# A change to a kernel

A Trainium2 kernel in raw Bass. Each change is traced through the code before it is run; then its result is given, and at the end why.

## The inputs

From the reference program:

~~~python
D_MODEL = 1024
BATCH = 1
SEQ = 512
DEPTH = 2
DEC_BATCH = 8
DEC_SEQ = 16
PAST_LEN = 512
CHUNK = 64
N_EVEN = (DEPTH + 1) // 2
N_ODD = DEPTH // 2
HEAD_DIM = 64
MIX_WIDTH = D_MODEL
FOX_WIDTH = MIX_WIDTH // 2
FOX_HEADS = FOX_WIDTH // HEAD_DIM
RW_WIDTH = MIX_WIDTH - FOX_WIDTH
RW_HEADS = RW_WIDTH // HEAD_DIM
W_LORA = 64
A_LORA = 64
G_LORA = 128
FOX_COLS = 3 * FOX_WIDTH + FOX_HEADS
RW_OFF_W = 3 * RW_WIDTH
RW_OFF_A = RW_OFF_W + W_LORA
RW_OFF_G = RW_OFF_A + A_LORA
RW_COLS = RW_OFF_G + G_LORA
EVEN_IN = FOX_COLS + RW_COLS
Q_BLOCK = 128
GM_CHUNK = 128
GM_GROUPS = 8
GM_WIDTH = D_MODEL
GM_GDIM = GM_WIDTH // GM_GROUPS
D_FF = 2816
FFN_RES_SCALE = 0.5
RMS_EPS = 1e-6
LN_EPS = 1e-5
GN_EPS = 64e-5
kernel_name = 'fox_rwkv7_gmlp_streaming_step'
~~~

The reference program's inputs, by name, type and shape:

~~~text
x_prompt: float32 [1, 512, 1024]
x_sample: float32 [8, 16, 1024]
cache_fox_k: float32 [1, 8, 512, 8, 64]
cache_fox_v: float32 [1, 8, 512, 8, 64]
cache_fox_logf: float32 [1, 8, 512, 8]
state_rwkv: float32 [1, 8, 8, 64, 64]
state_rwkv_shift: float32 [1, 8, 1, 1792]
norm_g: float32 [2, 6, 1024]
ffn_w_in: float32 [2, 2, 1024, 5632]
ffn_w_out: float32 [2, 2, 2816, 1024]
even_w_in: float32 [1, 1024, 3336]
fox_bf: float32 [1, 8]
rw_mu: float32 [1, 1792]
rw_w0: float32 [1, 512]
rw_w2: float32 [1, 64, 512]
rw_a0: float32 [1, 512]
rw_a2: float32 [1, 64, 512]
rw_g2: float32 [1, 128, 512]
rw_kk: float32 [1, 512]
rw_ka: float32 [1, 512]
rw_rk: float32 [1, 8, 64]
rw_ln_g: float32 [1, 512]
rw_ln_b: float32 [1, 512]
even_w_out: float32 [1, 1024, 1024]
gm_w_in: float32 [1, 1024, 2048]
gm_ln_g: float32 [1, 1024]
gm_ln_b: float32 [1, 1024]
gm_w_s: float32 [1, 8, 128, 128]
gm_b_s: float32 [1, 8, 128]
gm_w_out: float32 [1, 1024, 1024]
~~~

## The kernel

This version passes the check below. Parts that the changes do not touch are left out, as marked.

~~~python
import math
from contextlib import ExitStack
import concourse.bass as bass
from concourse import mybir
F32 = mybir.dt.float32
F32R = mybir.dt.float32r
ALU = mybir.AluOpType
ACT = mybir.ActivationFunctionType
AX = mybir.AxisListType.X
P = 128
D = 1024
KD = D // P
SEQ = 512
NSEQ, NEW = 8, 16
TT = SEQ // P + NSEQ * NEW // P
TOK = TT * P
# ... lines 17 to 20 left out
OUT_N = D // 512
FOXH, HEAD = 8, 64
# ... lines 23 to 27 left out
EVEN_BANKS = (4, 5, 6, 7, 0)
ODD_BANKS = (1, 2, 3, 4, 5)
# ... lines 30 to 43 left out
RW_DVE = {
    "first": """
        thrk pad kkr+ sig_g+ e+ scan+ ka+ kmod+ floor+ rbar+ khat+ p_end+ kk+ abar+ kka+ bhat+ bonus+ gb0+ gb1+ q_first+ q_unit+
    """.split(),
    "prompt": """
        gk0 gk1 lo-- kkr+ sig_g+ tn2 qn2 e+ scan+ yc- tn3 qn3 ka+ kmod+ tn4 qn4 rbar+ khat+ floor+
        tn5 qn5 p_end+ qn6 yn- kk+ abar+ kka+ bhat+ u0 bonus+ gb0+ sadd0 s0 gb1+ u1 q_first+ q_unit+
# ... lines 51 to 58 stand in the diff
    "first": """
        tanh_w+ tanh_g+ kk_sq+ sig_w+ sig_a+ ts0 ts1 p+ p_inv+ gate+ ts2 ts3 log+ inverse+
    """.split(),
    "prompt": """
        tanh_w+ tanh_g+ t_first hi-- b_tok k_tok v_tok a_tok y1a2 y1b2 sig_w+ G y1a3 y1b3 sig_a+
        kk_sq+ gate+ y1a4 y1b4 y_sq- p+ p_inv+ y1a5 y1b5 log+ y_log- y1a6 y1b6 y_inverse- inverse+ W
        u0 y_affine- u1 yt0 yt1
# ... lines 66 to 72 stand in the diff
    "first": """
        lora_wa+ lora_g+ ts0 ts1 norm+ ts2 ts3 bonus+ gram_b+
    """.split(),
    "prompt": """
        q_turn gram_k turn_b turn_k turn_v turn_a y1a2 y1b2 lora_wa+ tn2 qn2 G lora_g+ y1a3 y1b3
        mean- tn3 qn3 y1a4 y1b4 tn4 qn4 y1a5 y1b5 norm+ var- tn5 qn5 y1a6 y1b6 KV0 KV1 qn6 U W bonus+
        WS0 YB0 gram_b+ BU0 YA0 WS1 YB1 BU1 YA1
# ... lines 80 to 86 stand in the diff
    "first": """
        rk+ lt2+
    """.split(),
# ... lines 90 to 107 left out
def before(stage, what):
    total = 0
    for name, counts in STAGES.items():
        if name == stage:
            return total
        total += counts[what]
    raise KeyError(stage)
def build(nc, io):
    ctx = ExitStack()
    with ctx:
        def sb(name, shape, dt=F32):
            return ctx.enter_context(nc.sbuf_tensor(name, shape, dt))
        def sem(name):
            return ctx.enter_context(nc.semaphore(name))
        x = sb("x", [P, TT, D])
        y = sb("y", [P, TT, D])
        act_hi = sb("act_hi", [P, KD, TOK], F32R)
        act_lo = sb("act_lo", [P, KD, TOK], F32R)
# ... lines 126 to 128 left out
        with ExitStack() as states:
            state_raw, streams_state = (states.enter_context(nc.sbuf_tensor(n, [P, 4, NSEQ, HEAD], F32))
# ... lines 131 to 157 left out
        with ExitStack() as even:
            def eb(name, shape, dt=F32):
                return even.enter_context(nc.sbuf_tensor(name, shape, dt))
# ... lines 161 to 164 left out
            with ExitStack() as fox:
                def fb(name, shape, dt=F32):
                    return fox.enter_context(nc.sbuf_tensor(name, shape, dt))
# ... lines 168 to 184 left out
            with ExitStack() as wkv:
                def wb(name, shape, dt=F32):
                    return wkv.enter_context(nc.sbuf_tensor(name, shape, dt))
                rw_const = wb("rw_const", [P, RWC_N - 2 * 512])
                lora_wa, lora_g = wb("lora_wa", [P, 512]), wb("lora_g", [P, 512])
                tanh_w, sig_g = wb("tanh_w", [P, P]), wb("sig_g", [P, P])
# ... lines 191 to 200 stand in the diff
                return odd.enter_context(nc.sbuf_tensor(name, shape, F32))
            u_cols = ob("u_cols", [P, KD, TOK])
            ws, ws_t = ob("ws", [P, KD, P]), ob("ws_t", [P, KD, P])
            ws_new, ws_new_t = ob("ws_new", [P, KD, P]), ob("ws_new_t", [P, KD, P])
# ... lines 205 to 228 left out
        two_heads, eye, stream_rows = (rwc[n] for n in ("two_heads", "eye", "stream_rows"))
# ... lines 230 to 242 left out
        b_tok, k_tok, v_tok, a_tok = (xn_buf[:, 512 * i:512 * i + 512] for i in range(4))
        raw0, raw1 = (pair_raw[i][:, :, :].rearrange("p k c -> p (k c)") for i in range(2))
        G, u_tok, bT, kT = raw0[:, 0:512], raw0[:, 512:1024], raw1[:, 0:512], raw1[:, 512:1024]
        u_state, y_state = t0, t1
        rwflat = rw[:, :, :].rearrange("p i c -> p (i c)")
        state_out = rwflat[:, 0:2048].rearrange("p (j s k) -> p j s k", j=4, s=NSEQ)
        spread_u, spread_v = (rwflat[:, 4096 + 2048 * i:6144 + 2048 * i].rearrange("p (h s v) -> p h s v", h=8, s=4)
                              for i in range(2))
        ps = ctx.enter_context(nc.psum_tensor("ps", [P, 8, 512], F32))
# ... lines 252 to 260 left out
        s_row_raw = [sem("row_raw0"), sem("row_raw1")]
        s_row_hi = sem("row_hi_written")
        s_row_lo = sem("row_lo_written")
        s_row_mm = sem("row_products")
        s_out = sem("outputs_summed")
        s_evict = sem("outputs_read")
# ... lines 267 to 278 left out
        s_store, s_rsp = sem("y_stored"), sem("prompt_state_stored")
# ... lines 280 to 289 left out
        s_rwd, s_rwa, s_rwe, s_rwp = (sem(f"rw_{n}_steps") for n in ("dve", "act", "pe", "pool"))
# ... lines 291 to 295 left out
        s_early, s_ub, s_ug, s_gu = (sem(n) for n in ("early_rows_loaded", "u_times_bias", "u_times_gain", "gain_part"))
# ... lines 297 to 314 left out
        def sp_pair(sp, n, src_of):
            for c in range(2):
                sp.wait_ge(s_pair_lo[c], n + 1)
                sp.dma_start(pair_raw[c][:, :, :], src_of(c)).then_inc(s_pair_raw[c], 16)
# ... lines 319 to 328 stand in the diff
            act.activation(pair_hi[c][:, :, :], pair_raw[c][:, :, :], ACT.Copy).then_inc(s_pair_hi[c], 1)
        def dve_split_pair(dve, c, n):
# ... lines 331 to 333 left out
        def ring(base):
            return 2 if base == before("even_in", 1) else RING
        def act_split_row(act, i, base, half_base):
            n = ring(base)
            raw = early(i, base)
# ... lines 339 to 348 stand in the diff
        def dve_split_row(dve, i, base):
            n = ring(base)
            dve.wait_ge(s_row_hi, base + i + 1)
            raw = early(i, base)
            if raw is None:
                raw = row_raw[i % 2][:, :]
            dve.tensor_tensor(row_lo[i % n][:, :], raw, row_hi[i % n][:, :].bitcast(F32),
                              ALU.subtract).then_inc(s_row_lo, 1)
# ... lines 357 to 386 left out
        def split_ahead(eng, split, n):
            for c in range(2):
                split(eng, c, n)
        def row_products(pe, kt, base, left_hi, left_lo, g, k, t):
            i, bank = g * kt + k, (ODD_BANKS if g % 2 else EVEN_BANKS)[t]
            n = ring(base)
            for w, a in ((row_hi, left_hi), (row_hi, left_lo), (row_lo, left_hi)):
                mm = pe.matmul(ps[:, bank, :], a[:, k, t * P:(t + 1) * P], w[i % n][:, :],
                               start=(k == 0 and w is row_hi and a is left_hi),
                               stop=(k == kt - 1 and w is row_lo))
            if t == TT - 1:
                mm.then_inc(s_row_mm, 1)
            elif k == kt - 1:
                mm.then_inc(s_out, 1)
# ... lines 401 to 409 stand in the diff
                    for t in range(TT):
                        if k == 0 and g % 2 == 0 and t == 0:
                            pe.wait_ge(s_evict, (group_base + g) * TT + 1)
                        if k == 0 and g == 0 and t == TT - 1 and pairs_read is not None:
                            for h in range(2):
                                pe.wait_ge(s_pair_read[h], pairs_read)
                        if k == 0 and g % 2 == 1 and t == 3:
                            pe.wait_ge(s_evict, (group_base + g - 1) * TT + 3)
                        products(g, k, t)
                if by_row < kt:
                    for t in range(TT):
                        for k in range(by_row, kt):
                            if t == 0:
                                pe.wait_ge(s_row_lo, base + g * kt + k + 3)
                            if t >= 2 and k == by_row + 4 and m < NORMS:
                                if t == 2:
                                    pe.wait_ge(s_evict, (group_base + g) * TT + 1)
                                pe_turn(pe, m, t - 2)
                            products(g, k, t)
        def wait_output(eng, g, t, kt, base, group_base):
            if t < TT - 1:
                eng.wait_ge(s_out, (group_base + g) * (TT - 1) + t + 1)
            else:
                eng.wait_ge(s_row_mm, base + (g + 1) * kt)
        def splits_and_outputs(kt, groups, split, evict, last=True, first=0):
# ... lines 435 to 445 left out
        LOAD_AHEAD, SPLIT_AHEAD = 8, 4
        def first_pair_of(stage, c=0):
            n = before(stage, 0) + c * FF_K
            if stage == "even_in":
                src = lambda half: ew_in[:, :, half * P:(half + 1) * P]
            elif stage == "gm_in":
                src = lambda half: gm_in.rearrange("(k p) n -> p k n", p=P)[:, :, half * P:(half + 1) * P]
            else:
                f = int(stage[-1])
                w_in = io["ffn_w_in"][f // 2, f % 2].rearrange("(k p) n -> p k n", p=P)
                src = lambda half: w_in[:, :, c * FF_K * P + half * D_FF:c * FF_K * P + half * D_FF + P]
            return lambda sp: sp_pair(sp, n, src)
# ... lines 458 to 469 left out
        def pe_ffn(pe, f, m, m_next):
            for c in range(FF_CHUNKS):
                n0, r0, _, g0 = ffn_counts(f"ffn{f}", c)
# ... lines 473 to 483 left out
        def act_ffn(act, f, m):
            for c in range(FF_CHUNKS):
                n0, r0, h0, g0 = ffn_counts(f"ffn{f}", c)
# ... lines 487 to 508 left out
        def dve_ffn(dve, f):
            for c in range(FF_CHUNKS):
                n0, r0, h0, g0 = ffn_counts(f"ffn{f}", c)
# ... lines 512 to 534 left out
                def evict(g, t):
                    wait_output(dve, g, t, FF_K, r0, g0)
                    bank = (ODD_BANKS if g % 2 else EVEN_BANKS)[t]
                    dst = y[:, t, g * 512:(g + 1) * 512]
                    if c == 0:
                        dve.tensor_copy(dst, ps[:, bank, :]).then_inc(s_evict, 1)
                    else:
                        dve.wait_ge(s_evict, g0 * TT + 1)
                        dve.tensor_tensor(dst, dst, ps[:, bank, :], ALU.add).then_inc(s_evict, 1)
# ... lines 544 to 546 left out
        def act_norm_halves(act, m, groups):
            act.activation(warm[:, :], eps[:, 0:1], ACT.Sqrt)
            first = 10 * (m - 1)
            for t in range(TT):
                act.wait_ge(s_evict, (groups - 2) * TT + t + 2)
                if first + t:
                    act.wait_ge(s_sq[0], first + t)
                act.activation(squares[0][:, 0:512], y[:, t, 0:512], ACT.Square,
                               accum_out=stat[:, 0, t:t + 1]).then_inc(s_sq[0], 1)
# ... lines 556 to 583 left out
        def act_norm(act, m, scale, groups):
            first = 10 * (m - 1)
# ... lines 586 to 672 left out
        def sp_norm_gains(sp, m):
            layer, i = divmod(m, 3)
            if m:
                pl, pi = divmod(m - 1, 3)
                if m > 1:
                    sp.wait_ge(s_yg[0], 5 * (m - 1))
                    sp.wait_ge(s_yg[1], 5 * (m - 1))
                sp.dma_start(g_post[:, :], io["norm_g"][pl, 2 * pi + 1:2 * pi + 2, :].broadcast_to([P, D]))\
                  .then_inc(s_gpost, 16)
            if m < NORMS:
                if m:
                    sp.wait_ge(s_xn, 5 * m)
                sp.dma_start(g_pre[:, :], io["norm_g"][layer, 2 * i:2 * i + 1, :].broadcast_to([P, D]))\
                  .then_inc(s_gpre, 16)
# ... lines 687 to 1061 left out
        def pe_streams(pe):
# ... lines 1063 to 1087 left out
            def scores(b):
# ... lines 1089 to 1097 left out
                pe.matmul(ps[:, 5, 0:P], sel_all[:, b, :], c_all[:, SEQ:TOK], start=False, stop=False,
                          skip_group_check=True)
                pe.matmul(ps[:, 5, 0:P], ident[:, :], new_mask[:, b, :], start=False, stop=True,
                          skip_group_check=True).then_inc(s_sc2, 1)
# ... lines 1102 to 1226 left out
        def pool_streams(pool):
# ... lines 1228 to 1231 left out
            for h in range(2):
                rows = slice(64 * h, 64 * h + 64)
# ... lines 1234 to 1247 left out
        def head(j, h):
            return slice(P * j + HEAD * h, P * j + HEAD * h + HEAD)
        def part(n):
            return slice(HEAD * n, HEAD * n + HEAD)
# ... lines 1252 to 1257 left out
        def centred(X):
            return (t6, t7) if X == LAST else (yc, ysq)
# ... lines 1260 to 1263 left out
        V, A, E, L = (step_counts(steps) for steps in (RW_DVE, RW_ACT, RW_PE, RW_POOL))
# ... lines 1265 to 1267 left out
            def step(ins, name):
                assert next(names) == name, name
                ins.then_inc(signal, 1)
            return step
        DECAY = 0.5 * math.exp(-0.5)
        LAST = TT - 1
        def sp_rwkv_loads(sp):
# ... lines 1275 to 1280 left out
            sp.dma_start(lora_g[:, :], io["rw_g2"][0]).then_inc(s_rwc, 16)
            for j in range(4):
                for h in range(2):
# ... lines 1284 to 1293 stand in the diff
                else:
# ... lines 1295 to 1300 stand in the diff
            step(act.activation(sig_g[:, :], mixed(X, 13, 14)[:, 0, :], ACT.Tanh, scale=0.5), "tanh_g+")
        def act_kk_square(act, X, step):
            act.wait_ge(s_rwd, V["kkr", X])
            step(act.activation(t7, t6, ACT.Square), "kk_sq+")
        def act_sigmoid(act, X, step, i):
            act.wait_ge(s_rwe, E["lora_wa", X])
# ... lines 1307 to 1316 left out
        def act_gate(act, X, step):
            act.wait_ge(s_rwe, E["lora_g", X])
# ... lines 1319 to 1557 left out
        def pe_var(pe, X, step, bank):
            pe.wait_ge(s_rwa, A["y_sq", X])
            step(pe.matmul(ps[:, bank, :], two_heads, centred(X)[1], start=True, stop=True), "var-")
# ... lines 1561 to 1574 left out
        def pe_chunk(pe, X, step, c):
# ... lines 1576 to 1604 left out
            for src, keys in ((v_tok, gK), (u_tok, gB[X % 2])):
                for j, h, hh in each_head():
                    mm = pe.matmul(ps[part(h), 6 + c, part(j)],
                                   src[part(c), head(j, h)] if src is v_tok else src[part(c), part(hh)],
                                   keys[part(c), hh, 64:128], start=False, stop=(j == 3 and src is u_tok),
                                   skip_group_check=True)
# ... lines 1611 to 1617 left out
        def pe_rwkv_tile(pe, X):
# ... lines 1619 to 1636 left out
            if X:
                pe.wait_ge(s_rwa, A["gate", X + 1])
# ... lines 1639 to 1649 left out
        def pe_rwkv_streams(pe):
# ... lines 1651 to 1653 left out
            pe.wait_ge(s_rwd, V["s1", X - 1])
            pe.wait_ge(s_rwa, A["k_tok", X])
# ... lines 1656 to 1670 left out
            pe.wait_ge(s_rwa, A["ts3", -1])
            pe.wait_ge(s_rwa, A["prompt_state", X])
            pe.wait_ge(s_rwa, A["W", X])
            for q in range(NSEQ):
                for j, h, hh in each_head():
                    at = 4 * 512 + 256 * j + 2 * NEW * q
# ... lines 1677 to 1683 stand in the diff
                for c in range(2):
                    mm = pe.matmul(ps[part(c), h, part(j)], F4(u_state)[part(h), j, part(c)], ident[part(h), part(h)],
                                   start=False, stop=(j == 3), skip_group_check=True)
# ... lines 1687 to 1693 stand in the diff
                        mm = pe.matmul(ps[part(h), 6 + c, part(j)],
                                       src[part(c), head(j, h)] if src is v_tok else src[part(c), part(hh)],
# ... lines 1696 to 1733 stand in the diff
            if X > 1:
                act_y_hi(act, X - 2, step, "hi--")
            for bank, name, dst in ((4, "b", b_tok), (5, "k", k_tok), (6, "v", v_tok), (7, "a", a_tok)):
                act.wait_ge(s_rwe, E[f"turn_{name}", X])
                step(act.activation(dst, ps[:, bank, :], ACT.Copy), f"{name}_tok")
        def act_y1(act, X, step, lv):
            for i, name in enumerate("ab"):
                act.wait_ge(s_rwe, E[f"y1{name}{lv}", X])
                step(act.activation(y1[:, 256 * i:256 * i + 256], ps[:, i, 0:256], ACT.Copy), f"y1{name}{lv}")
        def act_G(act, X, step):
            act.wait_ge(s_rwe, E["G", X])
            step(act.activation(G, ps[:, 7, :], ACT.Copy), "G")
        def act_W(act, X, step):
            act.wait_ge(s_rwe, E["W", X])
            step(act.activation(ar[X % 2][:, :, 0, :].rearrange("p j (c t) -> p c j t", c=2),
                                ps[:, 2:4, 0:256].rearrange("p c (j t) -> p c j t", j=4), ACT.Copy), "W")
        def act_u(act, X, step, c):
            act.wait_ge(s_rwe, E[f"WS{c}", X])
            step(act.activation(u_tok[part(c), 0:256], ps[part(c), 0, 0:256], ACT.Copy), f"u{c}")
        def act_yt(act, X, step, c):
            act.wait_ge(s_rwe, E[f"YA{c}", X])
            if X:
                act.wait_ge(s_rwd, V["yc", X - 1])
            step(act.activation(F4(y_t)[:, :, part(c)], ps[:, 6 + c, 0:256].rearrange("p (j t) -> p j t", j=4), ACT.Copy),
                 f"yt{c}")
        def act_y_square(act, X, step, name):
            act.wait_ge(s_rwd, V["yc", X])
            step(act.activation(centred(X)[1], centred(X)[0], ACT.Square), name)
        def act_y_log(act, X, step, bank, tail):
            act.wait_ge(s_rwe, E["var", X])
            step(act.activation(centred(X)[1], ps[:, bank, :], ACT.Ln, bias=eps[:, 2:3], scale=1 / HEAD), "y_log" + tail)
        def act_y_root(act, X, step, tail):
            act.wait_ge(s_rwa, A["y_log", X])
            step(act.activation(centred(X)[1], centred(X)[1], ACT.Exp, scale=-0.5), "y_inverse" + tail)
        def act_y_affine(act, X, step, name):
            act.wait_ge(s_rwd, V["yn", X])
# ... lines 1770 to 1773 left out
        def act_y_hi(act, X, step, name):
            act.wait_ge(s_rwd, V["y_gate", X])
# ... lines 1776 to 1806 left out
        def act_rwkv_streams(act):
# ... lines 1808 to 1810 left out
            act.wait_ge(s_rwe, E["prompt_state", X])
            step(act.activation(prompt_state[:, :], ps[:, 5, 0:256], ACT.Copy), "prompt_state")
            act_y1(act, X, step, 2)
            act_y1(act, X, step, 3)
# ... lines 1815 to 1838 stand in the diff
            dve.wait_ge(s_rwe, E["gram_b", X])
            step(dve.tensor_tensor(gB[X % 2][:, 4 * h:4 * h + 4, :], F4(ps[:, 2 + h, :]),
                                   same(rwc["tril_s" if X == LAST else "tril_p"], 4), ALU.mult), f"gb{h}+")
# ... lines 1842 to 1846 left out
        def dve_gram_k(dve, X, step):
            dve.wait_ge(s_rwe, E["gram_k", X])
# ... lines 1849 to 1851 left out
        def dve_tn(dve, X, step, lv):
            dve.wait_ge(s_rwe, E[f"tn{lv}", X])
# ... lines 1854 to 1858 left out
        def dve_qn(dve, X, step, lv):
            dve.wait_ge(s_rwe, E[f"qn{lv}", X])
            dve.wait_ge(s_rwd, V["q_unit" if lv == 2 else f"qn{lv - 1}", X])
            step(dve.tensor_tensor(q_inv, q_inv, ps[:, 3, :], ALU.add), f"qn{lv}")
        def dve_yc(dve, X, step, bank, name):
            dve.wait_ge(s_rwe, E["mean", X])
            if 0 < X < LAST:
                dve.wait_ge(s_rwa, A["hi", X - 1])
                dve.wait_ge(s_rwd, V["lo", X - 1])
            step(dve.scalar_tensor_tensor(out=centred(X)[0], in0=ps[:, bank, :], scalar=-1 / HEAD, in1=y_t,
                                          op0=ALU.mult, op1=ALU.add), name)
        def dve_yn(dve, X, step, name):
            dve.wait_ge(s_rwa, A["y_inverse", X])
            dve.wait_ge(s_rwd, V["yc", X])
            step(dve.tensor_tensor(centred(X)[0], centred(X)[0], centred(X)[1], ALU.mult), name)
        def dve_y_bonus(dve, X, step, name):
            dve.wait_ge(s_rwa, A["y_affine", X])
            dve.wait_ge(s_rwd, V["bonus", X])
            step(dve.tensor_tensor(centred(X)[0], centred(X)[0], bonus[X % 3][:, :], ALU.add), name)
        def dve_y_gate(dve, X, step, name):
            dve.wait_ge(s_rwd, V["y_bonus", X])
            step(dve.tensor_tensor(centred(X)[0], centred(X)[0], gate[X % 3][:, :], ALU.mult), name)
        def dve_lo(dve, X, step, name):
            dve.wait_ge(s_rwd, V["y_gate", X])
            dve.wait_ge(s_rwa, A["hi", X])
            step(dve.tensor_tensor(act_lo[:, 4:8, columns_of(X)], F4(centred(X)[0]), act_hi[:, 4:8, columns_of(X)].bitcast(F32),
                                   ALU.subtract), name)
# ... lines 1886 to 1937 left out
        def dve_rwkv_streams(dve):
# ... lines 1939 to 1941 left out
            dve_lo(dve, X - 2, step, "lo--")
            for lv in (2, 3):
                dve_tn(dve, X, step, lv)
# ... lines 1945 to 1989 stand in the diff
            return stream_rows.rearrange("p (o s u) -> p o s u", o=1, u=1).broadcast_to([P, n, 4, HEAD])
        def pool_lt(pool, X, step, lv):
            pool.wait_ge(s_rwd, V["q_unit" if lv == 2 else "gb1", X])
            if lv > 3:
                pool.wait_ge(s_rwe, E[f"y1b{lv - 2}", X])
            if lv == 2 and X:
                pool.wait_ge(s_rwe, E["y1b6", X - 1])
# ... lines 1997 to 2019 left out
        def sp_mixer_out(sp, stage, w, load_next, first=0, last=OUT_N * KD, ahead=LOAD_AHEAD):
            r0 = before(stage, 1)
            for i in range(first, last):
                n, k = i // KD, i % KD
                if i == OUT_N * KD - ahead:
                    load_next(sp)
                sp_row(sp, i, r0, r0 // 2, w[k * P:(k + 1) * P, n * 512:(n + 1) * 512])
        def pe_mixer_out(pe, stage, m, first=0):
            pe_rows(pe, KD, OUT_N, before(stage, 1), before(stage, 2), act_hi, act_lo, lambda k: None, m, first)
        def act_mixer_out(act, stage, m, first=0):
            r0 = before(stage, 1)
            for i in range(first, OUT_N * KD):
                act_split_row(act, i, r0, r0 // 2)
                if i == KD + 3:
                    act_norm_halves(act, m, before(stage, 2) + OUT_N)
                if i == OUT_N * KD - SPLIT_AHEAD:
                    split_ahead(act, act_split_pair, before(stage, 0))
        def dve_mixer_out(dve, stage, first=0):
            r0, g0 = before(stage, 1), before(stage, 2)
            def evict(g, t):
                wait_output(dve, g, t, KD, r0, g0)
                bank = (ODD_BANKS if g % 2 else EVEN_BANKS)[t]
                dve.tensor_copy(y[:, t, g * 512:(g + 1) * 512], ps[:, bank, :]).then_inc(s_evict, 1)
            def split(i):
                dve_split_row(dve, i, r0)
                if i == OUT_N * KD - SPLIT_AHEAD:
                    split_ahead(dve, dve_split_pair, before(stage, 0))
            splits_and_outputs(KD, OUT_N, split, evict, last=False, first=first)
            return lambda t: evict(OUT_N - 1, t)
        N_GPAIR = STAGES["gm_in"][0]
        GROUPS = D // P
        HEAD_ROWS, AHEAD = 5, 7
# ... lines 2052 to 2060 stand in the diff
            sp.wait_ge(s_evict, g0 * TT + 1)
            with sp.Fori(1, N_GPAIR) as j:
                sp_pair(sp, n0 + j, lambda c: w[:, :, bass.ds(j * 256 + c * P, P)])
            sp.dma_start(ws[:, :, :], io["gm_w_s"][0].rearrange("g t s -> t g s")).then_inc(s_gm, 16)
# ... lines 2065 to 2071 left out
            sp.dma_start(ln_g[:, :], io["gm_ln_g"].broadcast_to([P, D])).then_inc(s_gm, 16)
            sp.dma_start(ln_b[:, :], io["gm_ln_b"].broadcast_to([P, D])).then_inc(s_gm, 16)
            for i in range(OUT_N * KD):
# ... lines 2075 to 2082 stand in the diff
            sp.dma_start(io["gv_s"][0].rearrange("s t d -> (s t) d"), v_new).then_inc(s_new_v, 16)
            sp.wait_ge(s_glo, TT)
            first_pair_of("ffn3")(sp)
# ... lines 2086 to 2088 left out
        def pe_gmlp(pe):
            n0, r0, g0 = (before("gm_in", i) for i in range(3))
# ... lines 2091 to 2107 left out
            def prepare(k):
                if k == 0:
                    pe.wait_ge(s_gm, 16 * spatial_loads)
                    turn_spatial(ws, 1, range(GROUPS)).then_inc(s_wt, 1)
                elif k == 1:
                    turn_spatial(ws_new, 3, range(4)).then_inc(s_wt, 1)
# ... lines 2114 to 2173 left out
        def act_gmlp(act):
            n0, r0, g0 = (before("gm_in", i) for i in range(3))
# ... lines 2176 to 2189 left out
            def evict(g, t):
                wait_output(act, g, t, KD, r0, g0)
                act.activation(y[:, t, g * 512:(g + 1) * 512], ps[:, (ODD_BANKS if g % 2 else EVEN_BANKS)[t], :],
                               ACT.Gelu, accum_out=ln_stat[:, g, t:t + 1]).then_inc(s_evict, 1)
# ... lines 2194 to 2209 left out
            def hi(t):
# ... lines 2211 to 2244 left out
        def dve_gmlp(dve):
            n0, r0, g0 = (before("gm_in", i) for i in range(3))
# ... lines 2247 to 2250 left out
            def rows(*which):
                for i in which:
                    dve_split_row(dve, i, r0)
# ... lines 2254 to 2290 left out
            def mean(t):
# ... lines 2292 to 2314 left out
            def lo(t):
# ... lines 2316 to 2348 left out
            dve.tensor_tensor(v_new, v_new, ln_b[:, :], ALU.add).then_inc(s_v_new, 1)
# ... lines 2350 to 2354 left out
        def _(sp):
# ... lines 2356 to 2359 left out
            first_pair_of("ffn0")(sp)
            sp_norm_gains(sp, 1)
            sp_ffn(sp, 0, first_pair_of("even_in"))
# ... lines 2363 to 2372 stand in the diff
            sp_ffn(sp, 1, first_pair_of("ffn2"))
            sp_norm_gains(sp, 4)
            sp_ffn(sp, 2, first_pair_of("gm_in"))
            sp_norm_gains(sp, 5)
# ... lines 2377 to 2388 left out
        def _(pool):
# ... lines 2390 to 2396 left out
            pool.affine_select(out=ident[:, :], in_=ident[:, :], compare_op=ALU.not_equal, fill=1.0,
                               base=0, pattern=[[-1, P]], channel_multiplier=1).then_inc(s_const, 1)
# ... lines 2399 to 2408 left out
            pool.memset(ws_new[:, :, :], 0.0).then_inc(s_ws0, 1)
# ... lines 2410 to 2412 left out
        def _(act):
            act.sem_inc(s_pair_read[0], 1)
# ... lines 2415 to 2419 left out
            act_streams(act)
            act_rwkv_first(act)
# ... lines 2422 to 2430 stand in the diff
            act_ffn(act, 2, 4)
            act_norm(act, 4, 0.5, before("gm_in", 2))
            act_gmlp(act)
            act_mixer_out(act, "gm_out", 5, AHEAD)
# ... lines 2435 to 2439 left out
        def _(dve):
            dve.sem_inc(s_pair_lo[0], 1)
            dve.sem_inc(s_pair_lo[1], 1)
            dve.sem_inc(s_pair_read[1], 1)
            dve.sem_inc(s_hid_lo, 1)
            dve.sem_inc(s_row_lo, 2)
            dve.sem_inc(s_evict, 1)
            dve_first_norm(dve)
            dve_norm(dve, 1, 0.5, dve_ffn(dve, 0))
            dve_even_in(dve)
            dve_prompt(dve)
            dve_streams(dve)
# ... lines 2452 to 2459 stand in the diff
            dve_norm(dve, 5, 1, dve_mixer_out(dve, "gm_out", AHEAD))
            dve.wait_ge(s_new_v, 16)
            dve_norm(dve, 6, 0.5, dve_ffn(dve, 3))
        @block.tensor
        def _(pe):
            pe.sem_inc(s_pair_mm[0], 1)
            pe.sem_inc(s_pair_mm[1], 1)
# ... lines 2467 to 2474 left out
            for X in range(4):
                pe_rwkv_tile(pe, X)
# ... lines 2477 to 2483 stand in the diff
            pe_mixer_out(pe, "gm_out", 5, HEAD_ROWS)
            pe_ffn(pe, 3, 5, 6)
OUTS = {"y_prompt": (1, SEQ, D), "y_sample": (NSEQ, NEW, D), "fk_p": (1, 1, SEQ, FOXH, HEAD),
# ... lines 2487 to 2527 left out
    arrays, io = {}, {}
    for name, a in given.items():
        arrays[f"in_{name}_dram"] = a
        io[name] = nc.dram_tensor(f"in_{name}_dram", a.shape, _mybir.dt.from_np(a.dtype), kind="ExternalInput").ap()
    for i, (name, shape) in enumerate(OUTS.items()):
        io[name] = nc.dram_tensor(f"out_{i}_dram", shape, _mybir.dt.float32, kind="ExternalOutput").ap()
# ... lines 2534 to 2536 left out
~~~

## The check

Each version is built for the chip and then run in the instruction-level simulator with its race detector on. The run must end, and the outputs must be finite and agree with the reference within bounds. A version can fail by a data race, a semaphore race, a deadlock, NaN or inf, wrong values, a read of memory that it has not written, or a refusal by the build. The simulator fills memory that was never written with NaN and refuses most reads of bytes that still belong to an earlier tile.

## Change 1, to the kernel above

~~~diff
--- before.py
+++ after.py
@@ -51,8 +51,8 @@
         sadd1 s1 y_bonus- y_gate-
     """.split(),
     "streams": """
-        gk0 gk1 lo-- tn2 qn2 tn3 qn3 yc- qn4 y0 u spread yn- yt y_bonus- yc y_gate- sadd0 s0 lo- yn
-        sadd1 s1 y_bonus sadd2 s2 y_gate sadd3 s3 lo so1 so3
+        gk0 gk1 lo-- tn2 qn2 tn3 qn3 yc- qn4 y0 u yt spread yc yn- y_bonus- y_gate- yn sadd0 s0 lo- y_bonus
+        sadd1 s1 y_gate lo sadd2 s2 sadd3 s3 so1 so3
     """.split(),
 }
 RW_ACT = {
@@ -66,7 +66,7 @@
     """.split(),
     "streams": """
         t_first hi-- b_tok k_tok v_tok a_tok prompt_state y1a2 y1b2 y1a3 y1b3 G y1a4 y1b4 y_sq- W uST
-        y_log- y_inverse- u y_affine- y_sq hi- y_log y_inverse y_affine hi so0 so2
+        u y_log- y_inverse- y_sq y_affine- y_log y_inverse hi- y_affine hi so0 so2
     """.split(),
 }
 RW_PE = {
@@ -80,7 +80,7 @@
     """.split(),
     "streams": """
         q_turn gram_k turn_b turn_k turn_v turn_a prompt_state y1a2 y1b2 tn2 qn2 G y1a3 y1b3 tn3 qn3
-        mean- y1a4 y1b4 qn4 U W ra var- UT Y mean su0 su1 var su2 su3 so0 so1 so2 so3
+        mean- y1a4 y1b4 qn4 U W ra var- UT Y mean var su0 su1 su2 su3 so0 so1 so2 so3
     """.split(),
 }
 RW_POOL = {
@@ -191,10 +191,12 @@
                 thrk = wb("two_heads_rk", [P, 4, P])
                 ar = [wb(f"ar{i}", [P, 4, 2, P]) for i in range(2)]
                 state = [wb(f"state{i}", [P, 256]) for i in range(2)]
-                gB_odd = wb("gB_odd", [P, 8, P])
-                gate = [wb(f"gate{i}", [P, 512]) for i in range(3)]
-                bonus = [wb(f"bonus{i}", [P, 512]) for i in range(3)]
                 p_end = [wb(f"p_end{i}", [P, 4 * NSEQ]) for i in range(2)]
+                gate = [wb("gate0", [P, 512])]
+                wb("to_rows_2_and_3", [P, 428])
+                gB_odd, gate2, bonus2 = wb("gB_odd", [P, 8, P]), wb("gate2", [P, 512]), wb("bonus2", [P, 512])
+                gate += [wb("gate1", [P, 512]), gate2]
+                bonus = [wb("bonus0", [P, 512]), wb("bonus1", [P, 512]), bonus2]
                 y_t, yc, ysq = (wb(n, [P, 512])[:, :] for n in ("y_t", "yc", "ysq"))
         with ExitStack() as odd:
             def ob(name, shape):
@@ -319,10 +321,17 @@
         def sp_row(sp, i, base, half_base, src):
             if early(i, base) is not None:
                 return
-            sp.wait_ge(s_row_lo, base + (i - 3 if 6 <= i < 8 and base in early_rows else i + 1))
+            last = i - 2 if early(i - 2, base) is None else i - 6
+            sp.wait_ge(s_row_lo, base + last + 3)
             sp.dma_start(row_raw[i % 2][:, :], src).then_inc(s_row_raw[i % 2], 16)
+        early_rows = {}
         def early(i, base):
-            return early_rows[base][i - 2] if base in early_rows and 2 <= i < 6 else None
+            return early_rows[base].get(i) if base in early_rows else None
+        def sp_early_rows(sp, base, rows, src_of):
+            if rows[0] > 2:
+                sp.wait_ge(s_row_lo, base + rows[0] - 7 + 3 + 3)
+            for i in rows:
+                sp.dma_start(early(i, base), src_of(i)).then_inc(s_early, 16)
         def act_split_pair(act, c, n):
             act.wait_ge(s_pair_raw[c], (n + 1) * 16)
             act.wait_ge(s_pair_mm[c], n + 1)
@@ -339,10 +348,10 @@
             if raw is None:
                 raw = row_raw[i % 2][:, :]
                 act.wait_ge(s_row_raw[i % 2], (half_base + i // 2 + 1) * 16)
-                if i < 2 and base in early_rows:
-                    act.sem_inc(s_row_raw[i], 32)
-            elif i == 2:
-                act.wait_ge(s_early, 16 * 4)
+                if i in (0, 1, 7, 8) and base in early_rows:
+                    act.sem_inc(s_row_raw[i % 2], 32)
+            elif i in (2, 9):
+                act.wait_ge(s_early, 16 * (8 * list(early_rows).index(base) + (4 if i == 2 else 8)))
             if base + i >= n:
                 act.wait_ge(s_row_mm, base + max(0, i - n + 1))
             act.activation(row_hi[i % n][:, :], raw, ACT.Copy).then_inc(s_row_hi, 1)
@@ -401,9 +410,9 @@
         def pe_rows(pe, kt, groups, base, group_base, left_hi, left_lo, left_ready, m=None, first=0, pairs_read=None):
             def products(g, k, t):
                 row_products(pe, kt, base, left_hi, left_lo, g, k, t)
-            for g in range(groups):
+            for g in range(first // kt, groups):
                 by_row = kt - TAIL if m is not None and g == groups - 1 else kt
-                for k in range(first if g == 0 else 0, by_row):
+                for k in range(first % kt if g == first // kt else 0, by_row):
                     pe.wait_ge(s_row_lo, base + g * kt + k + 3)
                     if g == 0:
                         left_ready(k)
@@ -1284,10 +1293,25 @@
                     sp.dma_start(state_raw[part(h), j, :, :], io["state_rwkv"][0, :, 2 * j + h].rearrange("s v k -> v s k"))\
                       .then_inc(s_st, 16)
         def sp_rwkv(sp):
+            r0 = before("even_out", 1)
+            def even_out_row(i):
+                return row_of(io["even_w_out"][0], i)
+            def rows(*which):
+                for i in which:
+                    sp_row(sp, i, r0, r0 // 2, even_out_row(i))
+            rows(0, 1)
+            sp.wait_ge(s_rwe, E["ts3", -1])
+            sp_early_rows(sp, r0, range(2, 6), even_out_row)
             sp.wait_ge(s_rwa, A["prompt_state", LAST])
             for h in range(2):
                 sp.dma_start(io["rs_p"][0, 0].rearrange("(p h) v k -> h v p k", h=2)[h],
                              prompt_state[part(h), :].rearrange("p (j k) -> p j k", j=4)).then_inc(s_rsp, 16)
+            rows(6, 7)
+            sp_early_rows(sp, r0, range(9, 13), even_out_row)
+            rows(8, 13)
+            sp.wait_ge(s_rwe, E["su0", LAST])
+            first_pair_of("ffn1")(sp)
+            rows(14)
             for j in range(4):
                 if j % 2:
                     sp.wait_ge(s_rwd, V[f"so{j}", LAST])
@@ -1295,6 +1319,9 @@
                     sp.wait_ge(s_rwa, A[f"so{j}", LAST])
                 for h in range(2):
                     store(sp, io["rs_s"][0, :, 2 * j + h].rearrange("s v k -> v s k"), state_out[part(h), j, :, :])
+                if j == 1:
+                    rows(15)
+            sp_norm_gains(sp, 2)
         p_kk, p_ka, p_rk, p_lng, p_lnb = (par[:, a:a + 4] for a in range(14, 34, 4))
         def act_tanhs(act, X, step):
             step(act.activation(tanh_w[0:64, :], mixed(X, 12, 13)[0:64, 0, :], ACT.Tanh), "tanh_w+")
@@ -1677,7 +1704,7 @@
                     mm = pe.matmul(flat[part(h), at:at + 2 * NEW], streams_state[part(h), j, q, :],
                                    ar[X % 2][part(h), j, :, NEW * q:NEW * q + NEW], start=True, stop=True)
             step(mm, "ra")
-            pe_var(pe, X - 1, step, 7)
+            pe_var(pe, X - 1, step, 2)
             pe.wait_ge(s_rwa, A["uST", X])
             pe.wait_ge(s_rwe, E["U", X])
             for j, h, hh in each_head():
@@ -1687,7 +1714,6 @@
             step(mm, "UT")
             pe.wait_ge(s_rwa, A["u", X])
             pe.wait_ge(s_rwd, V["u", X])
-            pe.wait_ge(s_rwa, A["y_log", X - 1])
             for src, keys in ((v_tok, gK), (u_tok, gB[X % 2])):
                 for j, h, hh in each_head():
                     for c in range(2):
@@ -1696,38 +1722,60 @@
                                        keys[part(c), hh, 64:128], start=(j == 0 and src is v_tok),
                                        stop=(j == 3 and src is u_tok), skip_group_check=True)
             step(mm, "Y")
+            r0 = before("even_out", 1)
+            def rows(k, tiles=range(TT)):
+                pe.wait_ge(s_row_lo, r0 + k + 3)
+                for t in tiles:
+                    row_products(pe, KD, r0, act_hi, act_lo, 0, k, t)
+            pe.wait_ge(s_rwd, V["y0", X])
+            pe.wait_ge(s_evict, before("even_out", 2) * TT + 1)
+            rows(0, (0, 1))
             pe.wait_ge(s_rwd, V["yt", X])
-            step(pe.matmul(ps[:, 2, :], two_heads, y_t, start=True, stop=True), "mean")
+            step(pe.matmul(ps[:, 3, :], two_heads, y_t, start=True, stop=True), "mean")
+            rows(0, (2, 3, 4))
+            pe.wait_ge(s_rwa, A["y_sq", X])
+            step(pe.matmul(ps[:, 1, :], two_heads, centred(X)[1], start=True, stop=True), "var")
             def state_update(j):
-                bank = (4, 0, 6, 4)[j]
-                if j == 0:
-                    pe.wait_ge(s_rwd, V["y0", X])
-                if j == 3:
-                    pe.wait_ge(s_rwd, V["sadd0", X])
+                if j:
+                    pe.wait_ge(s_rwd, V[f"sadd{j - 1}", X])
                 pe.wait_ge(s_rwp, L["spread_u", X])
                 pe.wait_ge(s_rwd, V["spread", X])
                 for w, values in ((k_tok, spread_v), (b_tok, spread_u)):
                     for h in range(2):
                         for c in range(2):
-                            mm = pe.matmul(ps[part(h), bank + c, 0:256], w[part(c), head(j, h)],
+                            mm = pe.matmul(ps[part(h), 2 + c, 0:256], w[part(c), head(j, h)],
                                            values[part(c), 4 * h + j, :, :].rearrange("p s v -> p (s v)"),
-                                           start=(w is k_tok), stop=(w is b_tok))
+                                           start=(w is k_tok), stop=(w is b_tok), skip_group_check=True)
                 step(mm, f"su{j}")
-            state_update(0)
-            state_update(1)
-            pe.wait_ge(s_rwa, A["y_sq", X])
-            step(pe.matmul(ps[:, 3, :], two_heads, centred(X)[1], start=True, stop=True), "var")
-            state_update(2)
-            state_update(3)
-            for j in range(4):
-                bank = (2, 3, 0, 1)[j]
+            def state_turn(j):
                 pe.wait_ge(s_rwd, V[f"s{j}", X])
-                pe.wait_ge(s_rwa, A["y_log", X])
                 for s in range(NSEQ):
                     for h in range(2):
-                        mm = pe.matmul(ps[part(h), bank, part(s)], streams_state[part(h), j, s, :],
+                        mm = pe.matmul(ps[part(h), SO_BANK[j], part(s)], streams_state[part(h), j, s, :],
                                        ident[part(h), part(h)], start=True, stop=True)
                 step(mm, f"so{j}")
+            rows(1)
+            pe.wait_ge(s_rwa, A["y_log", X - 1])
+            pe.wait_ge(s_rwd, V["yc", X])
+            state_update(0)
+            rows(2)
+            state_update(1)
+            rows(3)
+            pe.wait_ge(s_rwd, V["lo", X])
+            rows(4)
+            state_update(2)
+            rows(5)
+            state_update(3)
+            pe.wait_ge(s_rwa, A["y_log", X])
+            state_turn(0)
+            rows(6)
+            pe.wait_ge(s_rwd, V["sadd3", X])
+            state_turn(1)
+            pe.wait_ge(s_rwa, A["so0", X])
+            state_turn(2)
+            rows(7)
+            state_turn(3)
+        SO_BANK = (1, 2, 1, 3)
         def act_tokens(act, X, step):
             act.wait_ge(s_rwe, E["q_turn", X])
             step(act.activation(t_inv, ps[:, 2, :], ACT.Copy), "t_first")
@@ -1815,24 +1863,41 @@
             act_G(act, X, step)
             act_y1(act, X, step, 4)
             act_y_square(act, X - 1, step, "y_sq-")
+            r0 = before("even_out", 1)
+            def rows(*which):
+                for i in which:
+                    act_split_row(act, i, r0, r0 // 2)
+            act.wait_ge(s_rwe, E["y1b3", X])
+            act.wait_ge(s_rwd, V["y_gate", X - 2])
+            rows(0, 1, 2, 3)
             act_W(act, X, step)
             act.wait_ge(s_rwe, E["ra", X])
             step(act.activation(u_state.rearrange("p (j q t) -> p j q t", j=4, q=NSEQ), from_states(0), ACT.Copy), "uST")
-            act_y_log(act, X - 1, step, 7, "-")
-            act_y_root(act, X - 1, step, "-")
             act.wait_ge(s_rwe, E["UT", X])
             step(act.activation(u_tok[:, 0:256], ps[:, 0, 0:256], ACT.Copy), "u")
+            act_y_log(act, X - 1, step, 2, "-")
+            act_y_root(act, X - 1, step, "-")
+            act_y_square(act, X, step, "y_sq")
             act_y_affine(act, X - 1, step, "y_affine-")
-            act_y_square(act, X, step, "y_sq")
+            act_y_log(act, X, step, 1, "")
+            act_y_root(act, X, step, "")
             act_y_hi(act, X - 1, step, "hi-")
-            act_y_log(act, X, step, 3, "")
-            act_y_root(act, X, step, "")
             act_y_affine(act, X, step, "y_affine")
             act_y_hi(act, X, step, "hi")
-            for j in (0, 2):
+            def state(j):
                 act.wait_ge(s_rwe, E[f"so{j}", X])
-                step(act.activation(state_out[:, j, :, :], ps[:, (2, 0)[j // 2], :]
+                step(act.activation(state_out[:, j, :, :], ps[:, SO_BANK[j], :]
                                     .rearrange("p (s k) -> p s k", s=NSEQ), ACT.Copy), f"so{j}")
+            act.wait_ge(s_rwd, V["lo", X])
+            rows(*range(4, 12))
+            state(0)
+            rows(12, 13)
+            state(2)
+            rows(14)
+            act.wait_ge(s_rsp, 32)
+            act_norm_halves(act, 2, before("even_out", 2) + OUT_N)
+            rows(15)
+            split_ahead(act, act_split_pair, before("even_out", 0))
         def from_states(a):
             return flat[:, 4 * 512:6 * 512].rearrange("p (j q a t) -> p j q a t", j=4, q=NSEQ, a=2)[:, :, :, a, :]
         def dve_gram_b(dve, X, step, h):
@@ -1945,45 +2010,63 @@
                 dve_qn(dve, X, step, lv)
             dve_yc(dve, X - 1, step, 7, "yc-")
             dve_qn(dve, X, step, 4)
+            r0, g0 = before("even_out", 1), before("even_out", 2)
+            def rows(*which):
+                for i in which:
+                    dve_split_row(dve, i, r0)
+            rows(0, 1, 2, 3)
             dve.wait_ge(s_rwa, A["uST", X])
             step(dve.tensor_copy(y_state.rearrange("p (j q t) -> p j q t", j=4, q=NSEQ), from_states(1)), "y0")
             dve.wait_ge(s_rwe, E["UT", X])
             step(dve.tensor_copy(u_tok[:, 256:512], ps[:, 1, 0:256]), "u")
-            dve.wait_ge(s_rwd, V["u", X])
-            step(dve.tensor_tensor(spread_u[:, 4:8, :, :], over_streams(u_tok[:, 256:512], 4), streams_mask(4), ALU.mult),
-                 "spread")
-            dve_yn(dve, X - 1, step, "yn-")
             dve.wait_ge(s_rwe, E["Y", X])
             step(dve.tensor_tensor(F4(y_t).rearrange("p j (c t) -> p c j t", c=2),
                                    F4(y_state).rearrange("p j (c t) -> p c j t", c=2),
                                    ps[:, 6:8, 0:256].rearrange("p c (j t) -> p c j t", j=4), ALU.add), "yt")
-            dve_y_bonus(dve, X - 1, step, "y_bonus-")
+            dve.wait_ge(s_rwd, V["u", X])
+            step(dve.tensor_tensor(spread_u[:, 4:8, :, :], over_streams(u_tok[:, 256:512], 4), streams_mask(4), ALU.mult),
+                 "spread")
             def state_add(j):
-                bank = (4, 0, 6, 4)[j]
                 S = streams_state[:, j, :, :]
                 dve.wait_ge(s_rwe, E[f"su{j}", X])
                 step(dve.tensor_tensor(S.rearrange("p (c q) v -> p c q v", c=2), S.rearrange("p (c q) v -> p c q v", c=2),
-                                       ps[:, bank:bank + 2, 0:256].rearrange("p c (q v) -> p c q v", q=4), ALU.add),
-                     f"sadd{j}")
+                                       ps[:, 2:4, 0:256].rearrange("p c (q v) -> p c q v", q=4), ALU.add), f"sadd{j}")
                 dve.wait_ge(s_rwd, V[f"sadd{j}", X])
                 step(dve.tensor_tensor(S, S, p_end[X % 2][:, NSEQ * j:NSEQ * j + NSEQ]
                                        .rearrange("p (s o) -> p s o", o=1).broadcast_to([P, NSEQ, HEAD]), ALU.mult),
                      f"s{j}")
-            dve_yc(dve, X, step, 2, "yc")
+            def state_out_of(j):
+                dve.wait_ge(s_rwe, E[f"so{j}", X])
+                step(dve.tensor_copy(state_out[:, j, :, :], ps[:, SO_BANK[j], :].rearrange("p (s k) -> p s k", s=NSEQ)),
+                     f"so{j}")
+            def evict(g, t):
+                wait_output(dve, g, t, KD, r0, g0)
+                bank = (ODD_BANKS if g % 2 else EVEN_BANKS)[t]
+                dve.tensor_copy(y[:, t, g * 512:(g + 1) * 512], ps[:, bank, :]).then_inc(s_evict, 1)
+            dve_yc(dve, X, step, 3, "yc")
+            dve_yn(dve, X - 1, step, "yn-")
+            dve_y_bonus(dve, X - 1, step, "y_bonus-")
             dve_y_gate(dve, X - 1, step, "y_gate-")
+            dve_yn(dve, X, step, "yn")
             state_add(0)
             dve_lo(dve, X - 1, step, "lo-")
-            dve_yn(dve, X, step, "yn")
+            dve_y_bonus(dve, X, step, "y_bonus")
             state_add(1)
-            dve_y_bonus(dve, X, step, "y_bonus")
+            dve_y_gate(dve, X, step, "y_gate")
+            dve_lo(dve, X, step, "lo")
+            rows(*range(4, 10))
             state_add(2)
-            dve_y_gate(dve, X, step, "y_gate")
+            rows(10, 11)
             state_add(3)
-            dve_lo(dve, X, step, "lo")
-            for j in (1, 3):
-                dve.wait_ge(s_rwe, E[f"so{j}", X])
-                step(dve.tensor_copy(state_out[:, j, :, :], ps[:, (3, 1)[j // 2], :]
-                                     .rearrange("p (s k) -> p s k", s=NSEQ)), f"so{j}")
+            rows(12)
+            state_out_of(1)
+            rows(13)
+            for t in range(TT):
+                evict(0, t)
+            state_out_of(3)
+            rows(14, 15)
+            split_ahead(dve, dve_split_pair, before("even_out", 0))
+            return lambda t: evict(1, t)
         def over_streams(a, n):
             return a.rearrange("p (h o v) -> p h o v", h=n, o=1).broadcast_to([P, n, 4, HEAD])
         def streams_mask(n):
@@ -2052,9 +2135,15 @@
         FIRST, SECOND = range(0, 3), range(3, TT)
         spatial_loads = 4 + 2 * NSEQ
         gm_in = io["gm_w_in"][0]
-        early_rows = {before("gm_out", 1): [a[:, :, :].rearrange("p k c -> p (k c)")[:, 512 * h:512 * h + 512]
-                                            for a in (ws, ws_new) for h in range(2)]}
+        even_early = [state_raw[:, j, :, :].rearrange("p s v -> p (s v)") for j in range(4)]
+        early_rows[before("even_out", 1)] = {i + n: a for i, a in enumerate(even_early) for n in (2, 9)}
+        gm_early = [a[:, :, :].rearrange("p k c -> p (k c)")[:, 512 * h:512 * h + 512] for a in (ws, ws_new) for h in range(2)]
+        early_rows[before("gm_out", 1)] = {i + n: a for i, a in enumerate(gm_early) for n in (2, 9)}
         v_new = u_cols[:, :, :].rearrange("p k c -> p (k c)")[:, 0:D]
+        def row_of(w, i):
+            return w[i % KD * P:(i % KD + 1) * P, i // KD * 512:(i // KD + 1) * 512]
+        def gm_out_row(i):
+            return row_of(io["gm_w_out"][0], i)
         def sp_gmlp(sp):
             n0, r0, g0 = (before("gm_in", i) for i in range(3))
             w = gm_in.rearrange("(k p) n -> p k n", p=P)
@@ -2075,8 +2164,7 @@
                 n, k = i // KD, i % KD
                 if i == 13:
                     sp.wait_ge(s_wt, 3)
-                    for e, raw in enumerate(early_rows[before("gm_out", 1)], 2):
-                        sp.dma_start(raw, io["gm_w_out"][0][e * P:(e + 1) * P, 0:512]).then_inc(s_early, 16)
+                    sp_early_rows(sp, before("gm_out", 1), range(2, 6), gm_out_row)
                 sp_row(sp, i, r0, r0 // 2, gm_in[k * P:(k + 1) * P, D + n * 512:D + (n + 1) * 512])
         def sp_new_v_and_first_pair(sp):
             sp.wait_ge(s_v_new, 1)
@@ -2363,10 +2451,7 @@
             sp_even_in(sp)
             sp_even_outputs(sp)
             sp_streams(sp)
-            sp_mixer_out(sp, "even_out", io["even_w_out"][0], None, 0, 2)
             sp_rwkv(sp)
-            sp_norm_gains(sp, 2)
-            sp_mixer_out(sp, "even_out", io["even_w_out"][0], first_pair_of("ffn1"), 2)
             sp.wait_ge(s_rsp, 32)
             sp.wait_ge(s_store, sum(stores))
             sp_norm_gains(sp, 3)
@@ -2422,9 +2507,6 @@
             for X in range(4):
                 act_rwkv_tile(act, X)
             act_rwkv_streams(act)
-            act.wait_ge(s_rsp, 32)
-            act.wait_ge(s_rwd, V["so3", 4])
-            act_mixer_out(act, "even_out", 2)
             act_norm(act, 2, 1, before("ffn1", 2))
             act_ffn(act, 1, 3)
             act_norm(act, 3, 0.5, before("ffn2", 2))
@@ -2452,8 +2534,7 @@
             dve_rwkv_first(dve)
             for X in range(4):
                 dve_rwkv_tile(dve, X)
-            dve_rwkv_streams(dve)
-            dve_norm(dve, 2, 1, dve_mixer_out(dve, "even_out"))
+            dve_norm(dve, 2, 1, dve_rwkv_streams(dve))
             dve_norm(dve, 3, 0.5, dve_ffn(dve, 1))
             dve_norm(dve, 4, 0.5, dve_ffn(dve, 2))
             dve_gmlp(dve)
@@ -2477,7 +2558,7 @@
             pe_rwkv_streams(pe)
             pe.wait_ge(s_rwa, A["so2", 4])
             pe.wait_ge(s_rwd, V["so3", 4])
-            pe_mixer_out(pe, "even_out", 2)
+            pe_mixer_out(pe, "even_out", 2, KD)
             pe_ffn(pe, 1, 2, 3)
             pe_ffn(pe, 2, 3, 4)
             pe_gmlp(pe)
~~~

### Trace

1. The hunks in order.
- DVE, ACT and PE stream step lists are reordered.
- wkv allocation: `gate`, `bonus`, `gB_odd` and `p_end` move, with a 428-word filler.
- `sp_row` gets a new wait; `early` becomes a dict lookup; `sp_early_rows` is new and uses `s_early`.
- `act_split_row`: `s_row_raw` top-ups at i = 0, 1, 7, 8, and `s_early` waits at i = 2 and 9.
- `pe_rows` can start at a later group.
- `sp_rwkv` now loads the even_out rows and the first ffn1 pair.
- PE streams: var- in bank 2, mean in bank 3, var in bank 1, updates in banks 2 and 3, turns in banks 1, 2, 1, 3, with group 0 row products between them.
- ACT and DVE streams: the same interleaving of splits, evictions and norm halves.
- `early_rows` now has two entries, even_out and gm_out, each with keys 2..5 and 9..12.
- `sp_gmlp` calls `sp_early_rows(..., range(2, 6), gm_out_row)`.
- The engine bodies drop the even_out mixer calls; PE keeps `pe_mixer_out(pe, "even_out", 2, KD)`.

2. `sp_row` counts. Row i's low half brings `s_row_lo` to base + i + 3, since the DVE seeds 2. Row 0 waits base + 1, row 1 base + 2. Row 6: `early(4)` is set, so last = 0 and the wait is base + 3, row 0 split. Row 8 has last = 6. Row 13: `early(11)` is set, so last = 7. Row 15: `early(13)` is None, so last = 13. Each is the previous user of the same `row_raw` slot. This closes.

3. `s_row_raw` top-ups. Each parity has 8 rows, 4 of them early. Row 0 adds 32 for rows 2 and 4, so row 6 waits (half_base + 4) * 16: loads 0 and 6 give 32, the top-up 32, total 64. Row 8 adds 32 for rows 10 and 12. Row 7 does so for rows 9 and 11. Row 13 waits (half_base + 7) * 16: three loads (1, 7, 13) give 48, two top-ups 64, total 112. This closes.

4. Early rows of even_out. Index 0 in `early_rows`: i = 2 waits 64, i = 9 waits 128. `sp_rwkv` issues four loads, then four more after `s_row_lo` reaches base + 8, that is after row 5's low half. The second batch therefore neither overwrites unread rows nor contributes to the first wait. The first batch follows `E["ts3", -1]`, the last printed turn of `state_raw`. Total 128, met.

5. PSUM in the streams. Products of row 0 for t = 0 and 1 go to banks 4 and 5 after `V["y0", X]`; banks 6, 7 and 0 come after `V["yt", X]`, and bank 0's reader is covered by `A["u", X]` before Y. State updates in 2 and 3 wait for `A["y_log", X - 1]` and `V["yc", X]`. Turn 0 in bank 1 waits for `A["y_log", X]`, turn 1 in bank 2 for sadd3, turn 2 for `A["so0", X]`. Group 1 starts after so2 and so3; its t = 3 product in bank 4 waits for `(group_base + g - 1) * TT + 3`, which is two evictions past the seed. These close.

6. Do the ACT splits and PE turns wait in a ring? ACT does `rows(*range(4, 12))` before `state(0)`. Row 11 waits `s_row_mm >= base + 12 - n`. PE's `rows(7)` follows `state_turn(2)`, which waits `A["so0", X]`. With n = 4 this would need row 7's product and would be a cycle; with n = 5 it needs only row 6, which PE issues before that wait. RING's value is among the lines left out, so this place stays open.

7. The wkv layout. gate2 and bonus2 serve X = 2, gB_odd serves X = 3. ACT waits `E["y1b3", X]` and `V["y_gate", X - 2]` before rows 0 to 3, with X = 4; that gate step is X = 2's. The intended aliases have had their readers by then. The exact addresses depend on lines left out.

8. Early rows of gm_out. `early_rows[before("gm_out", 1)] = {i + n: a ... for n in (2, 9)}` makes rows 9, 10, 11 and 12 early too. Who loads them? `sp_row` begins `if early(i, base) is not None: return`, so `sp_mixer_out` skips them. The only early loads for this base in the diff are `sp_early_rows(sp, before("gm_out", 1), range(2, 6), gm_out_row)`. `sp_mixer_out` is printed and makes no such call. Lines left out around the gm_out call are unchanged, and neither `sp_early_rows` nor `gm_out_row` existed before, so they cannot call them.

9. The wait on the other side. `act_mixer_out(act, "gm_out", 5, AHEAD)` runs i from 7 to 15. At i = 9, `raw` is not None, and `i in (2, 9)` gives `act.wait_ge(s_early, 16 * (8 * 1 + 8))` = 256. Increments: even_out 8 * 16 = 128, gm_out 4 * 16 = 64, total 192. Row 2's wait, 16 * 12 = 192, is met exactly; row 9's 256 is never met.

10. Could another increment of `s_early` exist unseen? The passing code waits for only 64 there, exactly the four loads it printed; an unchanged extra load of rows 9 to 12 would have had no purpose, since those rows went through `row_raw`. The name's remaining uses are printed.

11. Consequence. ACT stops at row 9 of gm_out. DVE's `dve_split_row` for row 9 waits `s_row_hi >= base + 10` for ever, and PE waits for its `s_row_lo`. SP then stops too: row 13's load waits for row 7 and passes, but row 15's waits for row 13's low half. Nothing reads unwritten data first, because the ACT wait precedes the read.

12. Weighing. Step 9 is certain on every schedule: 192 against 256. Step 6 is a possible earlier cycle, and of the same class. Steps 2 to 5 found no race ahead of it. The forecast is a hang, at the latest in the gm_out projection, where the second batch of early rows is waited for and never loaded.

Verdict before the run: it deadlocks (chance of passing: 4 in 100).

### Result

The version deadlocked.

~~~text
DeadlockException: Deadlock detected!
simulate(): machine quiescent with 57 timeline(s) still parked — deadlock:
  core 0 I-1154: parked on SemWait { wait: SyncWait { sync_type: semaphore, id: 127, ant_name: Some("post_squares"), wait_mode: sem_ge_imm, wait_value: Some(41), wait_reg: None }, receive_overhead_ns: 35 }
  core 0 I-15432: parked on SemWait { wait: SyncWait { sync_type: semaphore, id: 124, ant_name: Some("outputs_read"), wait_mode: sem_ge_imm, wait_value: Some(88), wait_reg: None }, receive_overhead_ns: 29 }
[cut]
~~~

## Trying a fix

Steps 8 and 9 found this fault. The printed post_squares wait for 41 and outputs_read wait for 88 are likely downstream, in norm 5 and gm_out. The repair must supply the missing 64 of s_early by loading gm_out rows 9 to 12 in sp_mixer_out.

~~~diff
--- before.py
+++ after.py
@@ -2105,4 +2105,6 @@
             for i in range(first, last):
                 n, k = i // KD, i % KD
+                if i == 9:
+                    sp_early_rows(sp, r0, range(9, 13), lambda e: row_of(w, e))
                 if i == OUT_N * KD - ahead:
                     load_next(sp)
~~~

Four more loads bring s_early from 192 to 256, which row 9 awaits. Their wait for base + 8 is already implied by row 8's wait for base + 9, so the old readers of ws and ws_new are done. The risks are a left-out gm_out call that does not pass i = 9 through sp_mixer_out, later use of ws storage by left-out code, and a second fault behind this one. Chance of passing: 80 in 100.

The patched version passed the check.

The pass confirms that the missing `s_early` loads were the fault and that the left-out gm_out call takes i = 9 through `sp_mixer_out`; the patched version was not run on a chip. It cures the fault and gives up no part of the change. "The repair must supply the missing 64" is too strong: gm_out could keep only keys 2..5, if `act_split_row` also drops its top-ups at rows 7 and 8 for gm_out, and keeps them for even_out.

## Why change 1 failed

A wait for at least a count ends only if the increments issued reach it. The code's arithmetic decides the case. Before the change, gm_out rows 9 to 12 loaded through `row_raw` with their own `s_row_raw` counts, and only rows 2 to 5 used `s_early`. A chip would hang too: the Trainium skill's page on debugging hangs lists unsatisfiable semaphore waits as a cause (not run).

The trace in hindsight. Steps 8 and 9 decided it; recounted, both hold. Step 6's open ring question is settled for the simulator: the patched version keeps the same order of row 11 and `state_turn(2)` and passes, so no cycle lies there. Step 7 rested on addresses in left-out lines, as it said, and named only X = 3 for `gB_odd`, which also serves X = 1. Step 4's claim about `state_raw` leaned on left-out turn lines. Step 10's exclusion of unseen increments was an inference from the old wait of 64; the pass with four added loads agrees with it. Step 11's place for PE, the wait for row 9's `s_row_lo`, is not borne out: 88 is three more than a multiple of `TT`, which fits PE's wait `(group_base + g - 1) * TT + 3` in row 8, the first row of group 1, so PE probably stopped there, one row earlier. The printed part of the message names no engine, and the stage counts are left out, so this is inferred; the fault is the same either way.

To carry over. When a lookup table makes a loader skip rows and a semaphore wait counts replacement loads, total the increments per table entry at every call site, including a stage that the change touches only by sharing the new key pattern.
